# A change to a kernel

A Trainium2 kernel in raw Bass. Each change is traced through the code before it is run; then its result is given, and at the end why.

## The inputs

From the reference program:

~~~python
D_MODEL = 1024
BATCH = 1
SEQ = 1024
DEPTH = 1
DEC_BATCH = 1
DEC_SEQ = 64
PAST_LEN = 512
CHUNK = 64
EPS = 1e-6
BRANCH_W = D_MODEL // 2
GLA_HEADS = 4
GLA_DK = BRANCH_W // 8
GLA_DV = BRANCH_W // GLA_HEADS
GLA_LOWRANK = 16
GLA_TAU = 16.0
GDN_HEADS = 4
GDN_DK = BRANCH_W // GDN_HEADS
GDN_DV = BRANCH_W // GDN_HEADS
CONV_W = 4
S5_WIDTH = BRANCH_W
S5_GROUP = 16
S5_GROUPS = S5_WIDTH // S5_GROUP
S5_STATE = 64
GLA_QK = GLA_HEADS * GLA_DK
GLA_V = GLA_HEADS * GLA_DV
GDN_QK = GDN_HEADS * GDN_DK
GDN_V = GDN_HEADS * GDN_DV
GDN_CONV_CH = 2 * GDN_QK + GDN_V
IN_SIZES = (GLA_QK, GLA_QK, GLA_V, GLA_V, GLA_LOWRANK, GDN_CONV_CH, GDN_HEADS, GDN_HEADS, GDN_V, S5_WIDTH)
D_IN = 2 * GLA_QK + 2 * GLA_V + GLA_LOWRANK + GDN_CONV_CH + 2 * GDN_HEADS + GDN_V + S5_WIDTH
MOE_GROUPS = 4
EXPERTS_PER_GROUP = 4
N_EXPERTS = MOE_GROUPS * EXPERTS_PER_GROUP
TOP_K = 2
D_FF_EXPERT = D_MODEL // 4
kernel_name = 'hybrid_gla_gdn_s5_hmoe_streaming_step'
~~~

The reference program's inputs, by name, type and shape:

~~~text
x_prompt: float32 [1, 1024, 1024]
x_sample: float32 [1, 64, 1024]
c_prompt: float32 [1, 1024]
c_sample: float32 [1, 1024]
state_gla: float32 [1, 1, 4, 64, 128]
state_gdn: float32 [1, 1, 4, 128, 128]
cache_gdn_conv: float32 [1, 1, 3, 1536]
state_s5_re: float32 [1, 1, 32, 64]
state_s5_im: float32 [1, 1, 32, 64]
norm1_w: float32 [1, 1024]
norm2_w: float32 [1, 1024]
final_norm_w: float32 [1024]
w_ada: float32 [1, 1024, 6144]
b_ada: float32 [1, 6144]
w_in: float32 [1, 1024, 4120]
w_alpha_up: float32 [1, 16, 256]
b_alpha: float32 [1, 256]
gla_norm_w: float32 [1, 128]
conv_w: float32 [1, 4, 1536]
gdn_a_log: float32 [1, 4]
gdn_dt_bias: float32 [1, 4]
gdn_norm_w: float32 [1, 128]
s5_a_re: float32 [1, 32, 64]
s5_a_im: float32 [1, 32, 64]
s5_log_dt: float32 [1, 32]
s5_b_re: float32 [1, 32, 64, 16]
s5_b_im: float32 [1, 32, 64, 16]
s5_c_re: float32 [1, 32, 16, 64]
s5_c_im: float32 [1, 32, 16, 64]
s5_d: float32 [1, 512]
w_glu: float32 [1, 512, 512]
b_glu: float32 [1, 512]
w_br_a: float32 [1, 512, 1024]
w_br_b: float32 [1, 512, 1024]
w_br_c: float32 [1, 512, 1024]
w_gate: float32 [1, 1024, 3072]
b_gate: float32 [1, 3072]
w_out: float32 [1, 1024, 1024]
w_route_group: float32 [1, 1024, 4]
b_route_group: float32 [1, 4]
w_route_expert: float32 [1, 1024, 16]
b_route_expert: float32 [1, 16]
w_exp_gate: float32 [1, 16, 1024, 256]
w_exp_up: float32 [1, 16, 1024, 256]
w_exp_down: float32 [1, 16, 256, 1024]
~~~

## The kernel

This version passes the check below. Parts that the changes do not touch are left out, as marked.

~~~python
from contextlib import ExitStack
import numpy as np
import concourse.bass as bass
import concourse.mybir as mybir
F32 = mybir.dt.float32
I32 = mybir.dt.int32
U32 = mybir.dt.uint32
ALU = mybir.AluOpType
ACT = mybir.ActivationFunctionType
AX = mybir.AxisListType
P = 128
D = 1024
KD = D // P
SEQ = 1024
DEC = 64
TOK = SEQ + DEC
# ... lines 17 to 20 left out
BR = D // 2
KB = BR // P
HEADS = 4
GDK = 64
DV = 128
# ... lines 26 to 30 left out
GROUPS = 32
# ... lines 32 to 35 left out
NBP = SEQ // LB
NBS = DEC // LB
NB = NBP + NBS
# ... lines 39 to 54 left out
def stage_front(nc, g, d, out):
    with ExitStack() as ctx:
        def sb(name, shape, dt=F32):
            return ctx.enter_context(nc.sbuf_tensor("fr_" + name, shape, dt))
        def sem(name):
            return ctx.enter_context(nc.semaphore("fr_" + name))
        def flat(t):
            return t[:].rearrange("p a b -> p (a b)")
        END_S, END_P = NB, NB + 1
        y_cols = sb("y_cols", [P, GROUPS, NB])
        before = sb("before", [P, 2, PAIRS, NB + 2])
# ... lines 66 to 69 left out
        c_silu = sb("c_silu", [P, KD, 2])
        ends = sb("ends", [P, 2, 2, PAIRS])
        whole = sb("whole_turns", [P, PAIRS], I32)
        mix_space = g.mix[:].rearrange("p k t -> p (k t)")
        u_space = g.branch[:].rearrange("p k t -> p (k t)")
        y_space = y_cols[:].rearrange("p g b -> p (g b)")
# ... lines 76 to 81 left out
        def x_tile(i):
            return mix_space[:, D * i:D * i + D] if i < NT - 1 else y_space[:, 0:D]
# ... lines 84 to 88 left out
        u_chan = mix_space[:, KB * TOK:2 * KB * TOK].rearrange("p (k l b) -> p k l b", k=KB, l=LB)
        u_cols = u_space.rearrange("p (g b) -> p g b", b=NB)
        b_nat = t_space[0:16, 0:4 * D].rearrange("p (r x) -> p r x", r=2)
        c_nat = b_space[:, 0:512].rearrange("p (r t s) -> p r t s", r=2, t=4)
        mod_rows = s_space[0:2, 0:4 * 512].rearrange("p (c n) -> p c n", c=4)
        late_rows = b_space[0:98, 0:2 * 512].rearrange("p (j n) -> p j n", j=2)
        end_rows = b_space[0:64, 2048:2048 + P]
# ... lines 96 to 102 stand in the diff
        def carve(n):
            used[0] += n
            return small[:, used[0] - n:used[0]]
        rows_s5 = carve(P)[0:80]
# ... lines 107 to 129 left out
        ssq_done = sem("ssq_done")
# ... lines 131 to 166 left out
        v_done = sem("v_done")
        state_placed = sem("state_placed")
        scan = sem("scan")
        gate_in = [sem(f"gate_in{b}") for b in range(2)]
# ... lines 171 to 178 stand in the diff
        y_done = sem("y_done")
        y_stored = [sem(f"y_stored{b}") for b in range(2)]
        y_in = sem("y_in")
        ends_done = sem("ends_done")
# ... lines 183 to 185 left out
        ps = [ctx.enter_context(nc.psum_tensor(f"fr_ps{b}", [P, 512], F32)) for b in range(8)]
        block = ctx.enter_context(nc.Block())
        w_ada = rows_view(d["w_ada"][0])
        gate_view = rows_view(d["w_gate"][0])
        MOD = [(32 * (c % 4), c // 4) for c in range(8)]
# ... lines 191 to 197 stand in the diff
        table_tmp = glu_space[:, 512:512 + 4 * PAIRS * 8].rearrange("p (q a j) -> p q a j", q=4, a=PAIRS)
        block_pow = glu_space[:, 1024:1024 + 3 * PAIRS * (SEG + 1)].rearrange("p (r a j) -> p r a j", r=3, a=PAIRS)
        seg_step = glu_space[:, 1856:1856 + 4 * PAIRS].rearrange("p (s r a) -> p s r a", s=2, r=2)
        share = [glu_space[:, 512 * q:512 * q + 512].rearrange("p (r a j) -> p r a j", r=2, a=PAIRS) for q in range(2)]
        carry = b_space[:, 3072:3072 + 2 * PAIRS * (NSEG - 1)].rearrange("p (r a s) -> p r a s", r=2, a=PAIRS)
        @block.sync
        def _(sp):
# ... lines 205 to 210 left out
            sp.dma_start(x_tile(NT - 1)[0:DEC], d["x_sample"][0]).then_inc(x_in[NT - 1], 16)
            for k in range(KD):
                if k >= NSLAB:
                    sp.wait_ge(slab_used, k - NSLAB + 1)
                sp.dma_start(slabs[k % NSLAB], w_ada[:, k, 0:2 * D]).then_inc(slab_in[k % NSLAB], 16)
            sp.dma_start(w_u, rows_view(d["w_in"][0])[:, :, COL["u"]:COL["u"] + BR]).then_inc(w_u_in, 16)
            sp.dma_start(w_gate[:, 0], gate_view[:, :, 2 * D:2 * D + P]).then_inc(gate_in[0], 16)
            for ct in range(KB):
                sp.wait_ge(u_out, 3 * ct + 3)
                sp.dma_start(g.u_dram[P * ct:P * ct + P], u_chan[:, ct]).then_inc(u_stored, 16)
            sp.wait_ge(u_stored, 16 * KB)
            for l in range(LB):
                sp.dma_start(u_cols[GC * l:GC * l + GC], g.u_dram[:, l].rearrange("(g c) b -> c g b", c=GC)).then_inc(u_cols_in, 16)
            sp.dma_start(late_bias, d["b_ada"][:, 2 * D:6 * D]).then_inc(late_bias_in, 16)
# ... lines 225 to 234 stand in the diff
            late(4)
            late(5)
            late(6)
            late(7)
# ... lines 239 to 242 left out
            sp.wait_ge(late_done, 8)
            for j in range(4):
                sp.dma_start(g.mod_dram[:, 2 * D:6 * D].rearrange("w (b c) -> w b c", c=512)[:, j::4], late_rows[32 * j:32 * j + 2]).then_inc(late_stored, 16)
            for half in range(2):
                groups = slice(GROUPS // 2 * half, GROUPS // 2 * half + GROUPS // 2)
                rows = slice(BR // 2 * half, BR // 2 * half + BR // 2)
                sp.wait_ge(y_done, len(ROUNDS) * (half + 1))
                for l in range(LB):
                    sp.dma_start(g.y_dram[rows, l].rearrange("(g c) b -> c g b", c=GC), y_cols[GC * l:GC * l + GC, groups]).then_inc(y_stored[half], 16)
            sp.wait_ge(y_psum, 2 * len(ROUNDS))
            for half in range(2):
                sp.wait_ge(y_stored[half], 16 * LB)
                for ct in range(2 * half, 2 * half + 2):
# ... lines 256 to 262 left out
            sp.wait_ge(y_in, 16 * KB)
            sp.wait_ge(ends_stored, 64)
        @block.gpsimd
        def _(pool):
# ... lines 267 to 282 left out
            steps = [(t, slice(0, P), slice(0, P), 1.0) for t in (g.ones, g.upto, g.after)]
            steps += [(g.row_sel, slice(0, P), slice(0, 2 * P), 0.0)]
            steps += [(g.row_sel, slice(0, 64), slice(0, P), 1.0), (g.row_sel, slice(64, P), slice(P, 2 * P), 1.0)]
# ... lines 286 to 308 left out
        def _(pe):
# ... lines 310 to 317 left out
            def modulation(k):
                pe.wait_ge(slab_in[k % NSLAB], 16 * (k // NSLAB + 1))
                for c in range(4):
                    row, bank = MOD[c]
# ... lines 322 to 345 left out
            for h in range(2):
                for r in range(2):
                    for t in range(4):
                        last = nc.tensor.matmul(ps[3][ST * h:ST * h + ST, 256 * r + 64 * t:256 * r + 64 * t + 64], c_nat[:, r, t], picks[:, h],
                                                start=r == 0 and t == 0, stop=r == 1 and t == 3, skip_group_check=True)
# ... lines 351 to 361 left out
            for q in range(3 * KB):
# ... lines 363 to 380 left out
            for q in range(8):
# ... lines 382 to 384 left out
                for a in range(4):
                    pair, h = 4 * (q // 2) + a, q % 2
                    rows = slice(ST * h, ST * h + ST)
                    for r in range(2):
                        last = nc.tensor.matmul(lag_ps[:, a], b_pow[rows, r, pair, LB - 1, :], g.s5_c_pow[rows, r, pair, 0:LB, :],
                                                start=a == 0 and r == 0, stop=a == 3 and r == 1, skip_group_check=True)
# ... lines 391 to 406 left out
            for p in range(PAIRS):
                if p >= 4:
                    pe.wait_ge(v_done, p - 3)
                for r in range(2):
                    for h in range(2):
                        last = nc.tensor.matmul(ps[4 + p % 4][ST * h:ST * h + ST, NB * r:NB * r + NB],
                                                g.s5_b_cols[:, r, p, ST * h:ST * h + ST], u_cols[:, 2 * p + h],
                                                start=r == 0, stop=r == 1, skip_group_check=True)
# ... lines 415 to 429 stand in the diff
                if q == 0:
                    pe.wait_ge(v_done, PAIRS)
# ... lines 432 to 447 stand in the diff
                for a, p in enumerate(range(p0, p1)):
                    for r in range(2):
                        for h in range(2):
                            rows = slice(ST * h, ST * h + ST)
                            last = nc.tensor.matmul(banks[h][:, NB * a:NB * a + NB],
                                                    g.s5_c_pow[rows, r, p, 1:LB + 1, :].rearrange("p l c -> p (l c)"),
                                                    before[rows, r, p, 0:NB], start=False, stop=p == p1 - 1 and r == 1, skip_group_check=True)
                            if p == p1 - 1 and r == 1:
                                last.then_inc(y_psum, 1)
            for j in range(EARLY, KD):
                for n in range(3):
# ... lines 459 to 464 stand in the diff
            act.wait_ge(cols_mod_done, 1)
            nc.scalar.activation(c_silu[:].rearrange("p k w -> p w k"), cols_mod[:, 4 * KD:6 * KD].rearrange("p (w k) -> p w k", w=2), ACT.Silu).then_inc(silu_done, 1)
            def square(i):
                act.wait_ge(x_in[i], 16)
                if i == NT - 1:
                    act.wait_ge(pad_zero, 1)
                if i:
                    act.wait_ge(ssq_done, i)
                nc.scalar.activation(x_sq, x_tile(i), ACT.Square, accum_out=x_ssq[:, i:i + 1]).then_inc(ssq_done, 1)
                act.wait_ge(ssq_done, i + 1)
                nc.scalar.activation(x_std[:, i:i + 1], x_ssq[:, i:i + 1], ACT.Sqrt, scale=1.0 / D, bias=g.eps[:]).then_inc(std_done, 1)
            def unload(i):
                act.wait_ge(x_turned, i + 1)
                nc.scalar.activation(g.h[:, 0:4, P * i:P * i + P], ps[2 * (i % 2)][:].rearrange("p (k t) -> p k t", k=4), ACT.Copy).then_inc(raw_low, 1)
# ... lines 479 to 492 left out
            for c in range(2):
                row, bank = MOD[c]
                nc.scalar.activation(mod_rows[:, c], ps[6 + bank][row:row + 2, :], ACT.Copy).then_inc(mod_low, 1)
# ... lines 496 to 498 left out
            for a, b, who in SCALED:
                for k in range(1, KD, 2):
                    nc.scalar.activation(g.h[:, k, a:b], g.h[:, k, a:b], ACT.Identity, scale=norm_scale[:, k, who:who + 1],
                                         bias=mod_cols[:, k, who:who + 1]).then_inc(odd_done, 1)
            for q in range(3 * KB):
                ct, (at, width) = q // 3, BLOCK_PIECES[q % 3]
                act.wait_ge(u_psum, q + 1)
                nc.scalar.activation(u_chan[:, ct, :, at // LB:(at + width) // LB], ps[6 + q % 2][:, 0:width].rearrange("p (b l) -> p l b", l=LB),
                                     ACT.Copy).then_inc(u_out, 1)
            act.wait_ge(nat_turned, 1)
            for q in range(8):
                act.wait_ge(b_turned, q + 1)
                r, p = q // 4, 4 * (q % 4)
                nc.scalar.activation(g.s5_b_cols[:, r, p:p + 4, :], ps[q % 4][:].rearrange("p (a s) -> p a s", a=4), ACT.Copy).then_inc(b_cols_done, 1)
            def gates(j):
                for n, (at, width) in enumerate(PIECES):
                    act.wait_ge(gate_psum, 3 * j + n + 1)
                    nc.scalar.activation(g.mix[:, j, at:at + width], ps[n][:, 0:width], ACT.Sigmoid, bias=b_gate[:, j:j + 1]).then_inc(gate_done, 1)
                if j + 2 < KD:
                    act.dma_start(w_gate[:, j % 2], gate_view[:, :, 2 * D + P * (j + 2):2 * D + P * (j + 3)]).then_inc(gate_in[j % 2], 16)
            act.wait_ge(cols_mod_done, 1)
            gates(0)
            for p in range(PAIRS):
# ... lines 522 to 540 stand in the diff
        def _(dve):
            n = [0]
            def link(ins):
                n[0] += 1
                ins.then_inc(step, 1)
# ... lines 546 to 551 left out
            nc.vector.memset(x_tile(NT - 1)[DEC:P], 0.0).then_inc(pad_zero, 1)
# ... lines 553 to 586 left out
            for c in range(2, 4):
                row, bank = MOD[c]
                nc.vector.tensor_copy(mod_rows[:, c], ps[6 + bank][row:row + 2, :]).then_inc(mod_high, 1)
# ... lines 590 to 599 left out
            for a, b, who in SCALED:
                for k in range(0, KD, 2):
                    nc.vector.tensor_scalar(g.h[:, k, a:b], g.h[:, k, a:b], norm_scale[:, k, who:who + 1], mod_cols[:, k, who:who + 1],
# ... lines 603 to 727 left out
def stage_glu(nc, g, d):
    with ExitStack() as ctx:
# ... lines 730 to 737 left out
        ps = [ctx.enter_context(nc.psum_tensor(f"glu_ps{b}", [P, 512], F32)) for b in range(8)]
# ... lines 739 to 749 left out
        def _(pe):
            def gates(n):
                at, width = piece(n)
                for j in range(KB):
                    if n:
                        pe.wait_ge(gate_done, KB * (n - 1) + j + 1)
# ... lines 756 to 759 left out
            def project(n):
                at, width = piece(n)
                pe.wait_ge(done, KB * (n + 1))
# ... lines 763 to 779 left out
        def _(act):
            act.wait_ge(bias_loaded, 16)
            for n in range(3):
                at, width = piece(n)
                for j in range(KB):
                    act.wait_ge(psum, KB * n + j + 1)
                    if n:
                        act.wait_ge(done, KB * (n - 1) + j + 1)
                    nc.scalar.activation(gate[:, j, 0:width], ps[j][:, 0:width], ACT.Sigmoid, bias=bias[:, j:j + 1]).then_inc(gate_done, 1)
        @block.vector
        def _(dve):
            def glu(n):
                at, width = piece(n)
                dve.wait_ge(psum, KB * (n + 1))
                for j in range(KB):
                    dve.wait_ge(gate_done, KB * n + j + 1)
                    y = g.branch[:, j, at:at + width]
                    nc.vector.tensor_tensor(y, gate[:, j, 0:width], y, ALU.mult).then_inc(done, 1)
            def mix(n):
                l0, l1 = STRIPES[n]
                at, width = piece(n)
                for j in range(KD):
# ... lines 802 to 804 left out
                    nc.vector.tensor_tensor(to, to, ps[4 + q % 4][:, 0:width].rearrange("p (l b) -> p l b", b=NB), ALU.mult).then_inc(mixed, 1)
# ... lines 806 to 811 left out
QW = TOK // 4
# ... lines 813 to 822 left out
        self.bank = dict(zip(("x", "y", "z1", "z2"), banks))
        self.br_banks, self.raw, self.w_br, self.t, self.s, self.p1, self.v, self.sets = br_banks, raw, w_br, t, s, p1, v, sets
# ... lines 825 to 831 left out
        at = 2 * QW * r + QW * (int(name[2]) - 1)
# ... lines 833 to 859 left out
def pairs_tensor(nc, pe, g, m, group, r):
    R = ROUNDS_G * (group - 1) + r
# ... lines 862 to 864 left out
    for name, a, b, start in PRODUCTS:
# ... lines 866 to 875 left out
        for k in range(KH):
            last = nc.tensor.matmul(m.bank[name][:, 0:QW], m.weights(group, a, k), m.moving(g, r, b, k), start=start and k == 0, stop=k == KH - 1,
                                    skip_group_check=True)
# ... lines 879 to 884 left out
        at = 2 * QW * r + QW * quarter
# ... lines 886 to 888 left out
def pairs_scalar(nc, act, m, bias, group, r):
    R = ROUNDS_G * (group - 1) + r
# ... lines 891 to 893 left out
    nc.scalar.activation(m.p1, m.bank["x"][:, 0:QW], ACT.Copy).then_inc(m.p1_done, 1)
    for name, tile, quarter in OUTPUTS:
        to, j = m.out(R, name), 2 * group + tile
# ... lines 897 to 904 left out
        nc.scalar.activation(to, src, ACT.Sigmoid, bias=bias[:, j:j + 1]).then_inc(m.sig, 1)
def pairs_vector(nc, dve, g, m, group, r):
    R = ROUNDS_G * (group - 1) + r
    bank = {n: b[:, 0:QW] for n, b in m.bank.items()}
# ... lines 909 to 913 left out
    nc.vector.tensor_tensor(m.v, m.p1, bank["y"], ALU.add).then_inc(m.sums, 1)
# ... lines 915 to 927 left out
    for o, (name, tile, quarter) in enumerate(OUTPUTS):
        at, j = 2 * QW * r + QW * quarter, 2 * group + tile
        now, mix = m.out(R, name), g.mix[:, j, at:at + QW]
# ... lines 931 to 934 left out
        nc.vector.tensor_tensor(mix, mix, now, ALU.add).then_inc(m.add, 1)
def stage_gla(nc, g, d, out):
    with ExitStack() as ctx:
        def sb(name, shape, dt=F32):
            return ctx.enter_context(nc.sbuf_tensor(name, shape, dt))
        def sem(name):
            return ctx.enter_context(nc.semaphore("gla_" + name))
# ... lines 942 to 955 left out
        o_rows = work[:].rearrange("p (i c) -> p i c", i=NT)
# ... lines 957 to 965 left out
        o_sq = sb("gla_o_sq", [P, DV])
        ssq = sb("gla_ssq", [P, NT * HEADS])
# ... lines 968 to 974 left out
        o_psum, o_done, ssq_done, std_done, rstd_done, gated, o_turned, branch_done, stored, step = (sem(n) for n in (
# ... lines 976 to 980 left out
        ps = [ctx.enter_context(nc.psum_tensor(f"gla_ps{b}", [P, 512], F32)) for b in range(8)]
# ... lines 982 to 989 left out
        m = Pairs(sem, gate_ps + (ps[2],), br_ps + (ps[3],),
# ... lines 991 to 996 left out
                  p1=parts[8], v=parts[9], sets=(parts[0:4], parts[4:8]))
# ... lines 998 to 1010 left out
        def _(sp):
# ... lines 1012 to 1037 left out
            for who, chunks in enumerate((CHUNKS - 1, CHUNKS)):
                sp.wait_ge(state_done, chunks)
                sp.dma_start(out["gla"][who][0, 0].rearrange("(a h) s v -> (h s) a v", h=2), state[who][:]).then_inc(stored, 16)
# ... lines 1041 to 1062 left out
        def _(pool):
# ... lines 1064 to 1067 left out
            nc.gpsimd.memset(g.gla_qk[:, :, TOK:TP], 0.0).then_inc(pads, 1)
# ... lines 1069 to 1071 left out
            nc.gpsimd.memset(pre[:, :, TOK:TP], 0.0).then_inc(pads, 1)
# ... lines 1073 to 1075 left out
        def _(act):
            def unload_in(q):
# ... lines 1078 to 1085 left out
                nc.scalar.activation(dst, src, ACT.Silu if kind == "v" and n else ACT.Copy).then_inc(in_done, 1)
# ... lines 1087 to 1111 left out
            act.wait_ge(q_done, 1)
            nc.scalar.activation(expo, pre, ACT.Exp, scale=-1.0 / TAU).then_inc(exp_done, 1)
            for q in range(nc_ + 6, nc_ + len(ROWS)):
                unload_in(q)
# ... lines 1116 to 1129 stand in the diff
                    act.wait_ge(ds_psum, 2 * (i - 1))
                nc.scalar.activation(k_rows[:, i % 2], ps[i % 2][:, 0:2 * P], ACT.Copy).then_inc(k_rows_done, 1)
                if i:
                    unload_o(i - 1)
            unload_o(NT - 1)
            act.wait_ge(ssq_done, NT * HEADS)
            nc.scalar.activation(std[:], ssq[:], ACT.Sqrt, scale=1.0 / DV, bias=g.eps[:]).then_inc(std_done, 1)
# ... lines 1137 to 1145 left out
            for i in range(NT):
                n = P if i < NT - 1 else DEC
                act.wait_ge(o_turned, i + 1)
                nc.scalar.activation(g.branch[:, :, P * i:P * i + n], ps[i % 4][:].rearrange("p (h t) -> p h t", h=HEADS)[:, :, 0:n],
                                     ACT.Copy, scale=norm_col[:, 0:1]).then_inc(branch_done, 1)
# ... lines 1151 to 1155 left out
        def _(dve):
# ... lines 1157 to 1170 left out
            for i in range(NT):
                for half in range(2):
                    dve.wait_ge(att_psum, 2 * i + half + 1)
                    if i >= 2 and half == 0:
                        dve.wait_ge(o_psum, i - 1)
                    nc.vector.tensor_tensor(att[:, i % 2, half::2], pair_of(ps[2 + half]), g.upto[:].unsqueeze(1).broadcast_to([P, 2, P]),
                                            ALU.mult).then_inc(att_done, 1)
                for c in chunks_of(i):
# ... lines 1179 to 1193 left out
                    for a in range(2):
                        last = nc.vector.scalar_tensor_tensor(s[:, a], ps[4 + c][:, DV * a:DV * a + DV], factors[:, 2, a, n:n + 1], s[:, a],
# ... lines 1196 to 1200 left out
            dve.wait_ge(o_done, 2 * NT)
            for i in range(NT):
# ... lines 1203 to 1206 left out
                last.then_inc(gated, 1)
            dve.wait_ge(o_psum, NT)
            pairs_sums_of_h(nc, dve, g, m)
            dve.wait_ge(gated, NT)
            pairs_sums_of_weights(nc, dve, m, 1)
            for j in range(2):
                for n, (at, width) in enumerate(PIECES):
# ... lines 1214 to 1216 left out
                    mix, gate = g.mix[:, j, at:at + width], merge_gate[n][:, 0:width]
                    nc.vector.tensor_tensor(gate, gate, br_ps[n][:, 0:width], ALU.mult).then_inc(merge_added, 1)
                    dve.wait_ge(merge_added, q + 1)
                    nc.vector.tensor_tensor(mix, mix, gate, ALU.add).then_inc(merge_done, 1)
# ... lines 1221 to 1225 left out
        def _(pe):
            def product(q):
# ... lines 1228 to 1233 left out
                for k in range(KD):
                    if kind == "a":
                        at, width = PIECES[n]
                        rows = slice(32 * (k % 4), 32 * (k % 4) + 32)
                        last = nc.tensor.matmul(ps[q % 4][rows, 0:width], w_aa[:, k], g.h[:, k, at:at + width], start=k < 4, stop=k >= KD - 4,
                                                skip_group_check=True)
# ... lines 1240 to 1264 left out
            for i in range(NT):
# ... lines 1266 to 1293 left out
                if i:
                    pe.wait_ge(o_done, 2 * i)
                for h in range(HEADS):
                    a, half = h // 2, h % 2
                    nc.tensor.matmul(ps[6 + half][:, DV * a:DV * a + DV], att[:, b, h], g.gla_v[:, i, DV * h:DV * h + DV],
                                     start=a == 0, stop=False, skip_group_check=True)
                for c in chunks_of(i):
                    pe.wait_ge(mid_done, 2 * i + c + 1)
                    for h in range(HEADS):
                        a, half = h // 2, h % 2
# ... lines 1304 to 1329 left out
            pe.wait_ge(o_done, 2 * NT)
            gate_piece(0, 0, 2)
            for i in range(NT):
                n = P if i < NT - 1 else DEC
                pe.wait_ge(gated, i + 1)
# ... lines 1335 to 1348 left out
def stage_gdn_in(nc, g, d, out):
    with ExitStack() as ctx:
        def sb(name, shape, dt=F32):
            return ctx.enter_context(nc.sbuf_tensor("cv_" + name, shape, dt))
        def sem(name):
            return ctx.enter_context(nc.semaphore("cv_" + name))
# ... lines 1355 to 1384 left out
        ps = [ctx.enter_context(nc.psum_tensor(f"cv_ps{b}", [P, 512], F32)) for b in range(8)]
# ... lines 1386 to 1391 left out
        m = Pairs(sem, ps[0:2] + [ps[2], ps[3]], (),
# ... lines 1393 to 1395 left out
                  p1=g.gdn_spare[:], v=g.gdn_spare[:], sets=())
# ... lines 1397 to 1486 left out
        def _(pe):
# ... lines 1488 to 1534 left out
            def pair_products(group, r):
                R = 2 * (group - 1) + r
# ... lines 1537 to 1540 left out
                for name, a, b, start in PRODUCTS:
# ... lines 1542 to 1550 left out
                    for k in range(KH):
                        last = nc.tensor.matmul(m.bank[name][:, 0:QW], m.weights(group, a, k), m.moving(g, r, b, k), start=start and k == 0, stop=k == KH - 1,
                                                skip_group_check=True)
# ... lines 1554 to 1741 left out
def stage_gdn(nc, g, d, out):
    with ExitStack() as ctx:
        def sb(name, shape=(P, HEADS, P)):
            return ctx.enter_context(nc.sbuf_tensor("gd_" + name, list(shape), F32))
        def sem(name):
            return ctx.enter_context(nc.semaphore("gd_" + name))
# ... lines 1748 to 1780 left out
        S = {n: sem(n) for n in names}
        ps = [ctx.enter_context(nc.psum_tensor(f"gd_ps{b}", [P, HEADS, P], F32)) for b in range(8)]
# ... lines 1783 to 1845 left out
        def _(act):
            def squares(i):
                n = P if i < NT - 1 else DEC
                act.wait_ge(S["o_out"], i + 1)
                for h in range(HEADS):
# ... lines 1851 to 1853 left out
                    nc.scalar.activation(square[0:n], g.gdn_v[0:n, i, DV * h:DV * h + DV], ACT.Square,
                                         accum_out=g.gdn_ssq[0:n, q:q + 1]).then_inc(S["ssq"], 1)
# ... lines 1856 to 2007 left out
        def _(pe):
            def product(bank, lhs, rhs, done):
                for h in range(HEADS):
                    last = nc.tensor.matmul(ps[bank][:, h], lhs(h), rhs(h), start=h == 0, stop=h == HEADS - 1,
                                            skip_group_check=True)
                last.then_inc(S[done], 1)
            def corners(to, lhs, rhs, done, start=True, cs=(0, 1)):
                for h in range(HEADS):
                    for c in cs:
                        last = nc.tensor.matmul(to[rows(c), h], lhs(h, c), rhs(h, c), start=start and h == 0, stop=h == HEADS - 1,
                                                skip_group_check=True)
# ... lines 2019 to 2025 left out
            def gate(i, q):
# ... lines 2027 to 2033 left out
                for k in range(*SHARES[share]):
                    last = nc.tensor.matmul(gate_ps[:, 0:width], w_gate[:, c % 2, k], g.h[:, k, at:at + width], start=k == 0, stop=k == KD - 1,
                                            skip_group_check=True)
# ... lines 2037 to 2175 left out
def stage_out_merge(nc, g, d):
    with ExitStack() as ctx:
        def sb(name, shape):
            return ctx.enter_context(nc.sbuf_tensor("go_" + name, shape, F32))
        def sem(name):
            return ctx.enter_context(nc.semaphore("go_" + name))
        sums_space = sb("sums", [P, 4 * KH * P + KD * QW])
        ssq = g.gdn_ssq
# ... lines 2184 to 2196 left out
        ps = [ctx.enter_context(nc.psum_tensor(f"go_ps{b}", [P, 512], F32)) for b in range(8)]
        gate_ps, br_ps, turn_ps = ps[0:3], ps[3:6], ps[3:8]
        TURNS = len(turn_ps)
        rows = g.gdn_v[:].rearrange("p i c -> p (i c)")
        parts = [rows[:, 2 * KD * P + QW * q:2 * KD * P + QW * q + QW] for q in range(9)]
        t_spaces = [sums_space[:, 4 * KH * P:], g.rows_space[:, 0:KD * QW], g.rows_space[:, KD * QW:2 * KD * QW], g.rows_space[:, 2 * KD * QW:3 * KD * QW]]
        m = Pairs(sem, gate_ps + [ps[6]], br_ps + [ps[7]],
# ... lines 2204 to 2208 left out
                  p1=mix_gate[0][:, 0:QW], v=parts[8], sets=(parts[0:4], parts[4:8]))
# ... lines 2210 to 2215 left out
        def _(sp):
# ... lines 2217 to 2244 left out
            for j, chunk in enumerate((2, 4, 3)):
                for who in range(2):
                    sp.dma_start(g.mod_rows[:, j, who], g.mod_dram[who:who + 1, D * chunk:D * chunk + D].broadcast_to([P, D])).then_inc(g.rows_loaded, 16)
# ... lines 2248 to 2308 left out
        def _(act):
# ... lines 2310 to 2316 left out
            nc.scalar.activation(std[:], ssq[:], ACT.Sqrt, scale=1.0 / DV, bias=g.eps[:]).then_inc(std_done, 1)
# ... lines 2318 to 2327 left out
        def _(dve):
            nc.vector.tensor_tensor(ssq[:], ssq[:], q_unit, ALU.mult).then_inc(scaled, 1)
            dve.wait_ge(scaled, 1)
            nc.vector.tensor_tensor(ssq[:], ssq[:], q_unit, ALU.mult).then_inc(scaled, 1)
# ... lines 2332 to 2336 left out
            for i in range(NT):
                n = P if i < NT - 1 else DEC
                o = g.gdn_v[0:n, i].rearrange("p (h v) -> p h v", h=HEADS)
                nc.vector.tensor_tensor(o, o, std[0:n, HEADS * i:HEADS * i + HEADS].unsqueeze(2).broadcast_to([n, HEADS, DV]), ALU.mult).then_inc(normed, 1)
            dve.wait_ge(norm_loaded, 16)
            dve.wait_ge(gate_done, KB)
# ... lines 2343 to 2350 left out
            for j in range(2):
                for n, (at, width) in enumerate(PIECES):
# ... lines 2353 to 2355 left out
                    mix, now = g.mix[:, j, at:at + width], mix_gate[n][:, 0:width]
                    nc.vector.tensor_tensor(now, now, br_ps[n][:, 0:width], ALU.mult).then_inc(added, 1)
                    dve.wait_ge(added, q + 1)
                    nc.vector.tensor_tensor(mix, mix, now, ALU.add).then_inc(mixed, 1)
# ... lines 2360 to 2381 left out
def stage_project(nc, g, d):
    with ExitStack() as ctx:
        def sb(name, shape):
            return ctx.enter_context(nc.sbuf_tensor("pj_" + name, shape, F32))
        def sem(name):
            return (g.kept if name in SOFTWARE_DMA else ctx).enter_context(nc.semaphore("pj_" + name))
        w, rows, norm_row, w_route, b_route = g.w_out, g.mod_rows, g.norm_row, g.w_route, g.b_route
# ... lines 2389 to 2392 left out
        branch_sum = sb("branch_sum", [P, 2, D])
        t_sums = sb("t_sums", [P, 4, KH, 512])
        p1 = sb("p1", [P, 512])
        ssq = sb("ssq", [P, NT])
# ... lines 2397 to 2399 left out
        S = {n: sem(n) for n in ("pads scale added ssq std rstd scaled h2 stored0 stored1 stored2 "
                                 "proj_psum gated turned h2t logit_psum logit_out logit_turned made set_up picked "
                         "prod p1_done sums t_step s_step").split()}
        S.update(w_loaded=g.w_out_loaded, rows_loaded=g.rows_loaded, route_loaded=g.route_loaded)
        x_loaded = [sem(f"x_tile{i}") for i in range(NT)]
        stored = [S["stored0"], S["stored1"], S["stored2"]]
        ps = [ctx.enter_context(nc.psum_tensor(f"pj_ps{b}", [P, 512], F32)) for b in range(8)]
        block = ctx.enter_context(nc.Block())
        x1 = tiles_of(g.h)
        bank = {n: ps[b] for b, n in enumerate(("x", "y", "z1", "z2"))}
        s_sums = [g.mix[:, KH * (q % 2):KH * (q % 2) + KH, P * (q // 2):P * (q // 2) + P] for q in range(4)]
# ... lines 2411 to 2413 left out
        def tokens_of(i, half):
            return g.mix[:, KH * (half - 1):KH * half, P * i:P * i + P]
        @block.sync
        def _(sp):
            for i in range(NT - 1):
                sp.dma_start(x1[:, i, :], d["x_prompt"][0, P * i:P * i + P, :]).then_inc(x_loaded[i], 16)
            sp.dma_start(x1[0:DEC, NT - 1, :], d["x_sample"][0]).then_inc(x_loaded[NT - 1], 16)
            for i in range(NT):
                n = P if i < NT - 1 else DEC
# ... lines 2423 to 2435 left out
            nc.gpsimd.iota(place_i[:], pattern=[[1, P]], base=0, channel_multiplier=0).then_inc(S["made"], 1)
        @block.tensor
        def _(pe):
            def plain(i):
# ... lines 2440 to 2445 stand in the diff
                                                start=k == 0, stop=k == KD - 1)
                    last.then_inc(S["proj_psum"], 1)
            def stationary(pair, name, k):
                if name[0] == "s":
# ... lines 2450 to 2455 left out
            def products(pair, part):
                for name, a, b, start in PRODUCTS[part]:
# ... lines 2458 to 2461 left out
                    if start:
                        if pair == 0:
                            pe.wait_ge(S["gated"], {"x": 1, "y": 2, "z1": 3, "z2": 4}[name])
                        elif name == "x":
                            pe.wait_ge(S["gated"], 4 * pair + 2)
# ... lines 2467 to 2472 left out
                    for k in range(KH):
                        last = nc.tensor.matmul(bank[name][:], stationary(pair, a, k), moving(b, k), start=start and k == 0, stop=k == KH - 1,
                                                skip_group_check=True)
                    last.then_inc(S["prod"], 1)
            def project(i):
                if i in PLAIN:
                    plain(i)
                else:
                    products(i // 2 - 1, slice(0, 4) if i % 2 == 0 else slice(4, 7))
            def turn_logits(i):
                if i == 0:
                    pe.wait_ge(S["picked"], 1)
                return nc.tensor.matmul(ps[7][:, NL * i:NL * i + NL], logits[:, i % 2], g.pick[:, 0:NL], start=i == 0, stop=i == NT - 1, skip_group_check=True)
# ... lines 2486 to 2489 left out
            for i in range(NT):
# ... lines 2491 to 2501 left out
                for k in range(KD):
                    at = LIST * (k % 4)
                    last = nc.tensor.matmul(ps[6][at:at + LIST, 0:P], w_route[:, k], h2t[:, i % 2, k], start=k < 4, stop=k >= KD - 4,
                                            skip_group_check=True)
# ... lines 2506 to 2511 left out
        def _(dve):
            def sums_of_tokens(pair):
                one, two = ([tokens_of(i, half) for half in (1, 2)] for i in PAIR_TILES[pair])
                s1, s2, s3, s4 = s_sums
                if pair == 0:
                    dve.wait_ge(S["proj_psum"], 4)
# ... lines 2518 to 2536 left out
            def add_pair(pair):
                first, base, done = 4 + 4 * pair, 5 * pair, 7 * pair
                gate_row = [rows[:, 0, 0, 512 * c:512 * c + 512] for c in range(2)]
                to = [[branch_sum[:, t, 512 * c:512 * c + 512] for c in range(2)] for t in range(2)]
# ... lines 2541 to 2543 left out
                nc.vector.tensor_tensor(p1[:], p1[:], bank["y"][:], ALU.add).then_inc(S["sums"], 1)
                dve.wait_ge(S["sums"], base + 1)
                dve.wait_ge(S["prod"], done + 4)
                nc.vector.tensor_tensor(to[1][1], p1[:], bank["z1"][:], ALU.add).then_inc(S["sums"], 1)
# ... lines 2548 to 2554 left out
                nc.vector.tensor_tensor(to[0][0], bank["x"][:], gate_row[0], ALU.mult).then_inc(S["gated"], 2)
                dve.wait_ge(S["prod"], done + 6)
                nc.vector.tensor_tensor(to[0][1], p1[:], bank["z1"][:], ALU.add).then_inc(S["sums"], 1)
                dve.wait_ge(S["sums"], base + 4)
                nc.vector.tensor_tensor(to[0][1], to[0][1], gate_row[1], ALU.mult).then_inc(S["gated"], 1)
                dve.wait_ge(S["gated"], first + 3)
                add_x(2 * pair + 2)
                dve.wait_ge(S["prod"], done + 7)
                nc.vector.tensor_tensor(to[1][0], p1[:], bank["z2"][:], ALU.add).then_inc(S["sums"], 1)
                dve.wait_ge(S["sums"], base + 5)
                nc.vector.tensor_tensor(to[1][0], to[1][0], gate_row[0], ALU.mult).then_inc(S["gated"], 1)
                if pair + 1 < len(PAIR_TILES):
                    sums_of_tokens(pair + 1)
                dve.wait_ge(S["gated"], first + 4)
# ... lines 2569 to 2583 left out
            for who in range(2):
                nc.vector.scalar_tensor_tensor(rows[:, 1, who], rows[:, 1, who], 1.0, norm_row[:], ALU.add, ALU.mult).then_inc(S["scale"], 1)
# ... lines 2586 to 2591 left out
            def add_x(i):
                n = P if i < NT - 1 else DEC
                dve.wait_ge(x_loaded[i], 16)
                nc.vector.tensor_tensor(x1[0:n, i], x1[0:n, i], branch_sum[0:n, i % 2], ALU.add).then_inc(S["added"], 1)
            def add_branches(i):
                n, who = (P, 0) if i < NT - 1 else (DEC, 1)
# ... lines 2598 to 2604 stand in the diff
                who = 0 if i < NT - 1 else 1
                dve.wait_ge(S["std"], i + 1)
                nc.vector.reciprocal(rstd[:, i:i + 1], std[:, i:i + 1]).then_inc(S["rstd"], 1)
                dve.wait_ge(S["rstd"], i + 1)
# ... lines 2609 to 2612 left out
                nc.vector.scalar_tensor_tensor(h2[:, i % 3], x1[:, i], rstd[:, i:i + 1], rows[:, 1, who], ALU.mult, ALU.mult).then_inc(S["scaled"], 1)
                dve.wait_ge(S["scaled"], i + 1)
                nc.vector.tensor_tensor(h2[:, i % 3], h2[:, i % 3], rows[:, 2, who], ALU.add).then_inc(S["h2"], 1)
# ... lines 2616 to 2633 left out
        def _(act):
            def unload(i):
                for c in range(2):
# ... lines 2637 to 2639 left out
                    nc.scalar.activation(h2t[:, i % 2, 4 * c:4 * c + 4], ps[4 + c][:].rearrange("p (k t) -> p k t", k=4), ACT.Copy).then_inc(S["h2t"], 1)
            def square(i):
# ... lines 2642 to 2645 left out
                nc.scalar.activation(h2[:, i % 3], x1[:, i], ACT.Square, accum_out=ssq[:, i:i + 1]).then_inc(S["ssq"], 1)
                act.wait_ge(S["ssq"], i + 1)
                nc.scalar.activation(std[:, i:i + 1], ssq[:, i:i + 1], ACT.Sqrt, scale=1.0 / D, bias=g.eps[:]).then_inc(S["std"], 1)
            square(0)
            square(1)
            for pair, (one, two) in enumerate(PAIR_TILES):
# ... lines 2652 to 2654 left out
                nc.scalar.activation(p1[:], bank["x"][:], ACT.Copy).then_inc(S["p1_done"], 1)
# ... lines 2656 to 2663 left out
def stage_route(nc, g, d):
    with ExitStack() as ctx:
        def sb(name, shape, dt=F32):
            return ctx.enter_context(nc.sbuf_tensor("rt_" + name, shape, dt))
        def sem(name):
            return (g.kept if name in SOFTWARE_DMA else ctx).enter_context(nc.semaphore("rt_" + name))
        before, place, token, count, rank, reset, pick = g.not_before, g.place, g.token, g.count, g.rank, g.reset, g.pick
        at_i = sb("at_i", [P, 2, 2, NT], I32)
        at = sb("at", [P, 2, 2, NT])
# ... lines 2673 to 2702 left out
        S = {n: sem(n) for n in "step number exp_done psum hot summed listing_out listed rows_known weights_hot weights_summed weights_out weights_listed".split()}
        ps = [ctx.enter_context(nc.psum_tensor(f"rt_ps{b}", [P, 512], F32)) for b in range(6)]
# ... lines 2705 to 2722 left out
        def _(pe):
# ... lines 2724 to 2727 left out
            def sum_list(to, tiles):
                for q in range(2 * NT):
# ... lines 2730 to 2733 left out
                    last = nc.tensor.matmul(to[at:at + LIST, 0:P], tiles[0:n, k, i], row_hot[0:n, k, i], start=q < 3, stop=q >= 2 * NT - 3,
                                            skip_group_check=True)
# ... lines 2736 to 2836 left out
def stage_experts(nc, g, d, out):
    with ExitStack() as ctx:
        def sb(name, shape):
            return ctx.enter_context(nc.sbuf_tensor("ex_" + name, shape, F32))
        def sem(name):
            return (g.kept if name in SOFTWARE_DMA else ctx).enter_context(nc.semaphore("ex_" + name))
# ... lines 2843 to 2850 left out
        S = {n: sem(n) for n in ("stored low_turned high_turned xt_out gate_psum up_psum silu inner inner_turned inner_t "
                                 "down_psum y_out in_copied_act in_copied_dve down_copied gain_diff y_gain final_loaded half_added added ssq std rstd out_ready out_stored").split()}
        rows_in = [sem(f"rows_in{i}") for i in range(NT)]
        x1 = tiles_of(g.h)
        rows = [g.ring[:, i // 3, 2 * D * (i % 3):2 * D * (i % 3) + 2 * D].rearrange("p (k c) -> p k c", k=2) for i in range(NT)]
# ... lines 2856 to 2859 left out
        ssq, std, rstd = (g.row_sel[:, a:a + NT] for a in (64, 80, 96))
        ps = [ctx.enter_context(nc.psum_tensor(f"ex_ps{b}", [P, 512], F32)) for b in range(8)]
# ... lines 2862 to 2868 left out
        def _(sp):
            for who in range(2):
                sp.dma_start(g.gain[:, who], g.mod_dram[who:who + 1, 5 * D:6 * D].broadcast_to([P, D])).then_inc(g.gains_loaded, 16)
# ... lines 2872 to 2898 left out
        def _(pe):
# ... lines 2900 to 2910 left out
            def gate_up(s, place):
# ... lines 2912 to 2916 left out
                for f, (bank, done) in enumerate(((gate_ps, "gate_psum"), (up_ps, "up_psum"))):
                    for k in range(KD):
                        own = g.ring[:, place, FF * (2 * k + f):FF * (2 * k + f) + FF].rearrange("p r f -> p (r f)")
                        nc.tensor.matmul(bank[A, 0:FF], xt[:, s % 2, k, A], own, start=k == 0, stop=k == KD - 1, skip_group_check=True)
                        last = nc.tensor.matmul(bank[B, 0:FF], xt[:, s % 2, k, B], lane_in[:, s % 2, k, f], start=k == 0, stop=k == KD - 1,
                                                skip_group_check=True)
# ... lines 2923 to 2999 left out
        def _(dve):
# ... lines 3001 to 3017 left out
            def rows_out(s):
                dve.wait_ge(S["y_gain"], s + 1)
                for c in range(2):
                    half = slice(512 * c, 512 * c + 512)
# ... lines 3022 to 3072 left out
def build(nc, d, out):
    g = Shared()
    out = dict(y=out[0:2], gla=(out[2], out[7]), gdn=(out[3], out[8]), conv=(out[4], out[9]), s5=(out[5:7], out[10:12]))
    with ExitStack() as ctx:
# ... lines 3077 to 3091 left out
        g.after = sb("after", [P, P])
# ... lines 3093 to 3101 left out
        g.mix = sb("mix", [P, KD, TOK], mixes)
        branches = ctx.enter_context(ExitStack())
        g.branch = sb("branch", [P, KB, TOK], branches)
        with ExitStack() as tables:
# ... lines 3106 to 3117 left out
            late = ctx.enter_context(ExitStack())
# ... lines 3119 to 3204 left out
~~~

## The check

Each version is built for the chip and then run in the instruction-level simulator with its race detector on. The run must end, and the outputs must be finite and agree with the reference within bounds. A version can fail by a data race, a semaphore race, a deadlock, NaN or inf, wrong values, a read of memory that it has not written, or a refusal by the build. The simulator fills memory that was never written with NaN and refuses most reads of bytes that still belong to an earlier tile. The race detector takes semaphore waits and drains, with what follows from them, as order. Queue order serves between TensorE's matmuls and transposes, except in the row-tile case below; on another engine it does not order a compute instruction's write after an earlier compute instruction's read, whatever the distance. It also counts as data races, when nothing orders them, two engines on one PSUM bank and 32-partition quadrant, reads included; two matmuls from different row tiles of one tiling mode into one bank and quadrant; and two Pool instructions in which different Q7 cores both read or both write the same 16 partitions, the cores being counted from each operand's start partition. A wait on an engine's compute instruction covers its earlier compute instructions. Most reads of SBUF or PSUM bytes last written under another tensor's name are refused, padding included.

## Change 1, to the kernel above

~~~diff
--- before.py
+++ after.py
@@ -96,7 +96,7 @@
         b_pow = y_space[:, 0:4096].rearrange("p (r a l c) -> p r a l c", r=2, a=PAIRS, l=LB)
         tmp = s_space[:, 0:4096].rearrange("p (q r a x) -> p q r a x", q=2, r=2, a=PAIRS)
         lags = br_space[0:GC, 0:4096].rearrange("p (g l c) -> p g l c", g=GROUPS, l=LB)
-        late_slab = y_space[:, 0:4 * D]
+        late_slab = lambda k: mix_space[:, KB * TOK:KB * TOK + 4 * D] if k in MIX_SLABS else y_space[:, 0:4 * D]
         late_bias = mix_space[0:1, KB * TOK:KB * TOK + 4 * D]
         small = w_gate[:, 1].rearrange("p k c -> p (k c)")
         used = [0]
@@ -171,8 +171,10 @@
         gate_psum = sem("gate_psum")
         gate_done = sem("gate_done")
         late_bias_in = sem("late_bias_in")
-        late_in = sem("late_in")
+        late_in = [sem(f"late_in{b}") for b in range(2)]
+        MIX_SLABS = (1, 3, 5)
         late_used = sem("late_used")
+        bias_used = sem("bias_used")
         late_done = sem("late_done")
         late_stored = sem("late_stored")
         y_psum = sem("y_psum")
@@ -191,7 +193,8 @@
         SCALED = [(0, 368, 0), (368, 728, 0), (728, SEQ, 0), (SEQ, TOK, 1)]
         READY = [1, 2, 4]
         ROUNDS = [(0, 3), (3, 6), (6, 8), (8, 11), (11, 14), (14, 16)]
-        EARLY = 6
+        EARLY = 5
+        y_banks = (3, 6, 7)
         SEG = 16
         NSEG = NBP // SEG
         SCANNED = 3 * (SEG - 1) + 2 + 3 * (NSEG - 2) + 4 * (NSEG - 1) + 3
@@ -225,10 +228,13 @@
             sp.wait_ge(tables_done, 1)
             sp.dma_start(w_gate[:, 1], gate_view[:, :, 2 * D + P:2 * D + 2 * P]).then_inc(gate_in[1], 16)
             sp.wait_ge(lag_psum, 8)
-            sp.dma_start(late_slab, w_ada[:, 0, 2 * D:6 * D]).then_inc(late_in, 16)
+            sp.dma_start(late_slab(0), w_ada[:, 0, 2 * D:6 * D]).then_inc(late_in[0], 16)
             def late(k):
-                sp.wait_ge(late_used, k)
-                sp.dma_start(late_slab, w_ada[:, k, 2 * D:6 * D]).then_inc(late_in, 16)
+                if k == 1:
+                    sp.wait_ge(bias_used, 1)
+                else:
+                    sp.wait_ge(late_used, k if k == KD - 1 else k - 1)
+                sp.dma_start(late_slab(k), w_ada[:, k, 2 * D:6 * D]).then_inc(late_in[k in MIX_SLABS], 16)
             late(1)
             late(2)
             late(3)
@@ -415,15 +421,16 @@
                 last.then_inc(v_psum, 1)
             def late(k):
                 if k >= 0:
-                    pe.wait_ge(late_in, 16 * (k + 1))
+                    in_mix = k in MIX_SLABS
+                    pe.wait_ge(late_in[in_mix], 16 * len([q for q in range(k + 1) if (q in MIX_SLABS) == in_mix]))
                 for c in range(8):
                     row, bank = MOD[c]
                     if k < 0:
                         w, rhs = g.ones[0:1, 0:2], late_bias[:, 512 * c:512 * c + 512]
                     else:
-                        w, rhs = c_silu[:, k], late_slab[:, 512 * c:512 * c + 512]
+                        w, rhs = c_silu[:, k], late_slab(k)[:, 512 * c:512 * c + 512]
                     last = nc.tensor.matmul(ps[4 + bank][row:row + 2, :], w, rhs, start=k < 0, stop=k == KD - 1, skip_group_check=True)
-                last.then_inc(late_used, 1) if k >= 0 else None
+                last.then_inc(late_used if k >= 0 else bias_used, 1)
             pieces = [(j, n) for j in range(1, EARLY) for n in range(3)]
             for q, (j, n) in enumerate(pieces):
                 gate(j, n)
@@ -432,16 +439,15 @@
                     pe.wait_ge(late_bias_in, 16)
                     pe.wait_ge(masks_done, 1)
                     late(-1)
-                if q % 2 and q < 15 or q == 14:
-                    late(q // 2)
+                if q % 3:
+                    late(2 * (q // 3) + q % 3 - 1)
             pe.wait_ge(scan, SCANNED)
             pe.wait_ge(placed, 16 * LB)
-            pe.wait_ge(late_done, 8)
             for q, (p0, p1) in enumerate(ROUNDS):
-                if q >= 2:
-                    pe.wait_ge(y_done, 2 * (q - 1))
-                banks = ps[4 + 2 * (q % 2)], ps[5 + 2 * (q % 2)]
+                banks = [ps[y_banks[(2 * q + h) % 3]] for h in range(2)]
                 for h in range(2):
+                    if 2 * q + h >= 3:
+                        pe.wait_ge(y_done, 2 * q + h - 2)
                     for a, p in enumerate(range(p0, p1)):
                         nc.tensor.matmul(banks[h][:, NB * a:NB * a + NB], g.s5_toeplitz[:, 2 * p + h].rearrange("p l c -> p (l c)"),
                                          u_cols[:, 2 * p + h], start=a == 0, stop=False, skip_group_check=True)
@@ -459,6 +465,7 @@
                     gate(j, n)
                 if j == EARLY:
                     pe.wait_ge(ends_done, 4)
+                    pe.wait_ge(y_done, 2 * len(ROUNDS))
                     nc.tensor.transpose(ps[3][0:64, 0:P], ends[:].rearrange("p w r a -> p (w r a)"), g.ident[:]).then_inc(ends_turned, 1)
         @block.scalar
         def _(act):
@@ -522,19 +529,21 @@
                 act.wait_ge(v_psum, p + 1)
                 nc.scalar.activation(before[:, :, p, 1:NB + 1], ps[4 + p % 4][:, 0:2 * NB].rearrange("p (r n) -> p r n", r=2), ACT.Copy).then_inc(v_done, 1)
             for j in range(1, EARLY):
+                if j == KB:
+                    act.wait_ge(late_used, KD - 2)
                 gates(j)
             act.wait_ge(late_used, KD)
-            for c in range(8):
-                row, bank = MOD[c]
-                nc.scalar.activation(late_rows[row:row + 2, bank], ps[4 + bank][row:row + 2, :], ACT.Copy).then_inc(late_done, 1)
             for q, (p0, p1) in enumerate(ROUNDS):
                 for h in range(2):
                     act.wait_ge(y_psum, 2 * q + h + 1)
-                    nc.scalar.activation(y_cols[:, 2 * p0 + h:2 * p1:2], ps[4 + 2 * (q % 2) + h][:, 0:NB * (p1 - p0)].rearrange("p (a b) -> p a b", b=NB),
+                    nc.scalar.activation(y_cols[:, 2 * p0 + h:2 * p1:2], ps[y_banks[(2 * q + h) % 3]][:, 0:NB * (p1 - p0)].rearrange("p (a b) -> p a b", b=NB),
                                          ACT.Gelu_apprx_tanh).then_inc(y_done, 1)
             for j in range(EARLY, KD):
                 gates(j)
                 if j == EARLY:
+                    for c in range(8):
+                        row, bank = MOD[c]
+                        nc.scalar.activation(late_rows[row:row + 2, bank], ps[4 + bank][row:row + 2, :], ACT.Copy).then_inc(late_done, 1)
                     act.wait_ge(ends_turned, 1)
                     nc.scalar.activation(end_rows, ps[3][0:64, 0:P], ACT.Copy).then_inc(end_rows_done, 1)
         @block.vector
@@ -1116,14 +1125,14 @@
             def unload_o(i):
                 act.wait_ge(o_psum, i + 1)
                 for half in range(2):
-                    for a in range(2):
-                        h = 2 * a + half
-                        if i or half or a:
-                            act.wait_ge(ssq_done, HEADS * i + 2 * half + a)
-                        nc.scalar.activation(o_sq[:], ps[6 + half][:, DV * a:DV * a + DV], ACT.Square,
-                                             accum_out=ssq[:, HEADS * i + h:HEADS * i + h + 1]).then_inc(ssq_done, 1)
                     nc.scalar.activation(o_rows[:, i].rearrange("p (a h v) -> p h a v", a=2, h=2)[:, half], pair_of(ps[6 + half]),
                                          ACT.Copy).then_inc(o_done, 1)
+                act.wait_ge(o_done, 2 * i + 2)
+                for h in range(HEADS):
+                    if i or h:
+                        act.wait_ge(ssq_done, HEADS * i + h)
+                    nc.scalar.activation(o_sq[:], o_rows[:, i, DV * h:DV * h + DV], ACT.Square,
+                                         accum_out=ssq[:, HEADS * i + h:HEADS * i + h + 1]).then_inc(ssq_done, 1)
             for i in range(NT):
                 act.wait_ge(k_turned, i + 1)
                 if i >= 2:
@@ -2440,6 +2449,13 @@
                 n = P if i < NT - 1 else DEC
                 if i == NT - 1:
                     pe.wait_ge(S["gated"], 2 * (NT - 1) - 2)
+                    for k in range(KD):
+                        for c in range(2):
+                            last = nc.tensor.matmul(ps[c][n * c:n * c + n], g.mix[:, k, P * i:P * i + n], w[:, k, 512 * c:512 * c + 512],
+                                                    start=k == 0, stop=k == KD - 1, skip_group_check=True)
+                            if k == KD - 1:
+                                last.then_inc(S["proj_psum"], 1)
+                    return
                 for c in range(2):
                     for k in range(KD):
                         last = nc.tensor.matmul(ps[2 * (i % 2) + c][0:n], g.mix[:, k, P * i:P * i + n], w[:, k, 512 * c:512 * c + 512],
@@ -2598,7 +2614,8 @@
                 for c in range(2):
                     half = slice(512 * c, 512 * c + 512)
                     dve.wait_ge(S["proj_psum"], 2 * PLAIN.index(i) + c + 1)
-                    nc.vector.tensor_tensor(branch_sum[0:n, i % 2, half], ps[2 * (i % 2) + c][0:n], rows[0:n, 0, who, half], ALU.mult).then_inc(S["gated"], 1)
+                    at = slice(DEC * c, DEC * c + DEC) if who else slice(0, P)
+                    nc.vector.tensor_tensor(branch_sum[0:n, i % 2, half], ps[2 * (i % 2) + c][at], rows[at, 0, who, half], ALU.mult).then_inc(S["gated"], 1)
                 dve.wait_ge(S["gated"], 2 * i + 2)
                 add_x(i)
             def normalise(i):
~~~

### Trace

1. The diff, hunk by hunk.
 - `late_slab` becomes a function: k in (1, 3, 5) lies in `mix_space` from `KB * TOK`, other k in `y_space`.
 - `late_in` becomes two semaphores; `MIX_SLABS` and `bias_used` are new.
 - `EARLY` goes 6 to 5; `y_banks = (3, 6, 7)`.
 - SP `late(k)` gets new waits.
 - PE `late(k)` gets per-slab waits, and `bias_used` counts the bias pass.
 - PE schedule: `q % 3` decides the late calls; the y rounds rotate three banks and drop `late_done`.
 - PE waits for all `y_done` before the transpose into `ps[3]`.
 - ACT: a wait at `j == KB`; late rows are unloaded after `gates(EARLY)`; y banks renamed.
 - GLA `unload_o`: copy first, squares read `o_rows`.
 - Project: the last tile puts half c at partitions 64c of `ps[c]`, and DVE reads them there.

2. Slab bounds. TOK = 1088, KB = 4, so the mix slab is columns 4352..8447 of 8704. `y_space` has 32 * 136 = 4352 columns and the slab takes 4096. Both fit, and no tensor grows. `MIX_SLABS` is assigned before the first call of the lambda, so the name resolves.

3. Does the first full-height mix slab overwrite live bytes? The region held `u_chan`, whose stores SP waits for (`u_stored, 16 * KB`) before it issues anything later. The bias row is at partition 0 there; `late(1)` waits `bias_used` 1, incremented by the last of the eight bias matmuls. The Trainium skill's TensorE page says matmuls complete in program order, so the other seven have read it. Old x tiles there were consumed before `u_chan` could be written and stored. Other views made in the left-out lines 76 to 88 cannot be checked; nothing printed puts one here.

4. SP reuse by hand. k=2 waits `late_used` 1 (slab 0 read). k=3 waits 2 (slab 1 read). k=4 waits 3 (slab 2), k=5 waits 4 (slab 3), k=6 waits 5 (slab 4). k=7 is a y slab after 6 and waits 7. Every overwrite follows the right reader.

5. Can an increment of another DMA meet a `late_in` wait? `late_in[0]` gets k = 0, 2, 4, 6, 7; PE waits 16, 32, 48, 64, 80. `late_in[1]` gets 1, 3, 5; PE waits 16, 32, 48. Each next DMA on either semaphore is issued only after the previous one was consumed, so one is in flight per semaphore. This satisfies the DMA page's warning about shared semaphores.

6. PE schedule. `pieces` has 4 * 3 = 12 entries. q=1 gives late(0), q=2 late(1), q=4 late(2), q=5 late(3), q=7 late(4), q=8 late(5), q=10 late(6), q=11 late(7). All eight run once, in order, after late(-1) at q=0.

7. `gates(4)` on ACT writes `g.mix[:, 4]`, columns 4352..5439, inside the mix slab. Is the slab still being read? At `j == KB`, ACT waits `late_used` 6, which means late(5), the last mix slab, was read. Could this deadlock? late(5) is at q=8, before gate(4, 0) at q=9, and needs only gates up to j=3, which ACT has served. SP's late(5) needs 4. No cycle. Gates 5 to 7 come later still.

8. y_cols. ACT writes `y_cols`, the other slab, after `act.wait_ge(late_used, KD)`. late(7) has been read by then. Closed.

9. y bank rotation. With s = 2q + h, the bank is `y_banks[s % 3]`. s=0,1,2 take 3,6,7. s=3 (q=1, h=1) takes bank 3 and waits `y_done` 1, the unload of s=0. s=6 takes bank 3 and waits 4, the unload of s=3. s=11 takes bank 7 and waits 9, the unload of s=8. ACT uses the same formula. The wait for s=2q+1 asks for slots of the previous round only, and all of those products are already issued, so no cycle. Half h now changes row tiles in a bank from slot to slot; the ACT unload between the slots orders them.

10. First use of bank 3. It was used by the b and c turns and perhaps the lag products. `v_done` 16 is an ACT increment, which covers the b-column unload of `ps[3]` in ACT order. The C columns and lags feed `placed`, which is waited. Banks 6 and 7 held v products, all unloaded at `v_done` 16. The exact lag readers are left out, but their results must precede `placed`.

11. Dropping `late_done` on PE: the late sums stay in `ps[4]` and `ps[5]`, which the rounds no longer touch. ACT reads them after `late_used` 8. Does the later unload stall SP in a cycle? SP waits `late_done` 8 before its y stores. ACT gets there after `gates(5)`, whose weights ACT itself loaded in `gates(3)`; PE reaches gate(5) after rounds needing only `y_done`. Then PE waits `ends_done`, and `y_done` 12, already produced before ACT's gates(5). ACT's `ends_turned` wait follows. `ps[3]` is free for the transpose because slot 9 is unloaded. No cycle appears.

12. GLA. `o_rows[:, i]` viewed as (a h v) at `[:, half]` puts head 2a+half at DV * h, where the square now reads. ACT waits `o_done` 2i+2 first, so the read follows the copy. `ssq_done` runs 4i+h, and the `o_sq` reuse is ordered. PE reuses banks 6 and 7 on `o_done` 2i, and the squares no longer read those banks. Can DVE's gating overwrite `o_rows` during a square? `o_done` 2*NT no longer covers the last squares. The gating needs rstd, from std, which waits `ssq_done` NT * HEADS; the reciprocal and its waits are in left-out lines, but the value cannot be formed without them.

13. Project, i = 8, n = 64. c=0 writes `ps[0][0:64]`, c=1 writes `ps[1][64:128]`: the same banks as 2 * (8 % 2) + c, guarded by the same `gated` 14. K is 128 for both, so there is one row tile and separate banks, and each start flag clears its own bank and quadrants. `proj_psum` reaches 5 then 6; DVE waits 5 then 6.

14. DVE operands there: PSUM at partition 64 and `rows[64:128, 0, 1, half]`, with output `branch_sum[0:64]`. Only one input is in SBUF and one in PSUM, so the two-SBUF-input quadrant rule does not apply. The rows were loaded by `broadcast_to([P, D])`, so partitions 64..127 hold the same decode row. `at` is 0:128 for prompt tiles. The output shape is 64 on all operands, and the values match.

15. Weighing. The riskiest new access is `gates(4)` over the mix slab, closed by `act.wait_ge(late_used, KD - 2)`; next is the square on `o_rows` against the gating, closed by the data chain through std. What remains is unseen views over the mix region and unseen readers of bank 3. The forecast is a pass.

Verdict before the run: it passes the check (chance of passing: 86 in 100).

### Result

The version passed the check.

## Why change 1 passed

A near version failed with a semaphore race:

~~~text
SemaphoreRace: SP (I-102) increments semaphore 186:fr_late_in from 16 to 32 and is not ordered after PE (I-774)'s wait for it >= 16, which can be met by SP (I-100) (incremented it to 16) and also by this update: on hardware the wait may pass after either.
~~~

From that version to this one:

~~~diff
--- before.py
+++ after.py
@@ -97,5 +97,5 @@
         tmp = s_space[:, 0:4096].rearrange("p (q r a x) -> p q r a x", q=2, r=2, a=PAIRS)
         lags = br_space[0:GC, 0:4096].rearrange("p (g l c) -> p g l c", g=GROUPS, l=LB)
-        late_slab = lambda k: mix_space[:, KB * TOK:KB * TOK + 4 * D] if k in (1, 3, 5) else y_space[:, 0:4 * D]
+        late_slab = lambda k: mix_space[:, KB * TOK:KB * TOK + 4 * D] if k in MIX_SLABS else y_space[:, 0:4 * D]
         late_bias = mix_space[0:1, KB * TOK:KB * TOK + 4 * D]
         small = w_gate[:, 1].rearrange("p k c -> p (k c)")
@@ -172,5 +172,6 @@
         gate_done = sem("gate_done")
         late_bias_in = sem("late_bias_in")
-        late_in = sem("late_in")
+        late_in = [sem(f"late_in{b}") for b in range(2)]
+        MIX_SLABS = (1, 3, 5)
         late_used = sem("late_used")
         bias_used = sem("bias_used")
@@ -228,5 +229,5 @@
             sp.dma_start(w_gate[:, 1], gate_view[:, :, 2 * D + P:2 * D + 2 * P]).then_inc(gate_in[1], 16)
             sp.wait_ge(lag_psum, 8)
-            sp.dma_start(late_slab(0), w_ada[:, 0, 2 * D:6 * D]).then_inc(late_in, 16)
+            sp.dma_start(late_slab(0), w_ada[:, 0, 2 * D:6 * D]).then_inc(late_in[0], 16)
             def late(k):
                 if k == 1:
@@ -234,5 +235,5 @@
                 else:
                     sp.wait_ge(late_used, k if k == KD - 1 else k - 1)
-                sp.dma_start(late_slab(k), w_ada[:, k, 2 * D:6 * D]).then_inc(late_in, 16)
+                sp.dma_start(late_slab(k), w_ada[:, k, 2 * D:6 * D]).then_inc(late_in[k in MIX_SLABS], 16)
             late(1)
             late(2)
@@ -421,5 +422,6 @@
             def late(k):
                 if k >= 0:
-                    pe.wait_ge(late_in, 16 * (k + 1))
+                    in_mix = k in MIX_SLABS
+                    pe.wait_ge(late_in[in_mix], 16 * len([q for q in range(k + 1) if (q in MIX_SLABS) == in_mix]))
                 for c in range(8):
                     row, bank = MOD[c]
~~~

The place most easily broken is the overlap of slab DMAs. `late(1)` on SP waits only `bias_used` 1, and PE gives that increment in `late(-1)`, before its wait for slab 0. Slabs 0 and 1 can therefore be in flight together.

In the near version both incremented the single `late_in`, and PE waited `16 * (k + 1)`. The message names SP I-102 raising it from 16 to 32 without order after PE I-774's wait for >= 16. Likely I-100 is slab 0, I-102 slab 1 and I-774 the wait in `late(0)`. Part of each DMA's 16 could then meet that wait.

Here `late_in[k in MIX_SLABS]` splits the counts. `late_in[0]` serves k = 0, 2, 4, 6, 7 with waits 16 to 80; `late_in[1]` serves 1, 3, 5 with waits 16, 32, 48. `sp.wait_ge(late_used, k if k == KD - 1 else k - 1)` holds each further DMA until PE has passed its wait on the previous one of the same semaphore: k=2 needs 1, k=3 needs 2, k=7 needs 7.

The deciding rule shows in the message and is in the Trainium skill's DMA page: where a wait takes only the first one's count while a second DMA is in flight, one semaphore per in-flight slot, since early completions of a second DMA can fill the first one's count.

The trace in hindsight. Step 5 decided it: it listed both count series and showed one DMA in flight per semaphore, which is exactly what the near version lacked. Step 4 supplied the `late_used` values behind it, and steps 6 and 7 the PE schedule and the absence of a cycle; recounted, they agree with the code. Steps 3, 10 and 12 rested partly on left-out lines: other views of the mix region, the readers of bank 3, and the reciprocal's waits before gating. The pass settles those doubts for the simulator; nothing was run on a chip.

To carry over. When a slab load is double-buffered and the consumer waits for each DMA's count in turn, check that each semaphore has at most one DMA in flight, by finding for every DMA the wait that puts it after the consumer's wait on the previous increment of that same semaphore, or after that increment itself.
